# Ordering of the sum-of-squares passes on the Vector and Scalar engines in the fused attention, SwiGLU and embedding trunk

A Trainium2 kernel in raw Bass, reviewed for correctness before it was run.

## The reference

~~~python
import math
import jax, jax.numpy as jnp
from jax import lax
import numpy as np
D_MODEL = 2048
BATCH = 1
SEQ = 256
DEPTH = 1
N_MIXERS = 3
EPS = 1e-6
PLE_DIM = 256
D_FF = -(-8 * D_MODEL // (3 * 256)) * 256
SB_HEAD_DIM = 128
SB_HEADS = D_MODEL // SB_HEAD_DIM
Q_BLOCK = 128
S5_GROUP = 16
S5_GROUPS = D_MODEL // S5_GROUP
S5_STATE = 64
S5_CHUNK = 128
ML_HEADS = 8
ML_QK_DIM = D_MODEL // ML_HEADS // 2
ML_V_DIM = D_MODEL // ML_HEADS
ML_NQK = ML_HEADS * ML_QK_DIM
ML_IN = 2 * ML_NQK + 2 * D_MODEL + 2 * ML_HEADS
ML_CHUNK = 128
N_SB = (DEPTH + 2) // N_MIXERS
N_S5 = (DEPTH + 1) // N_MIXERS
N_ML = DEPTH // N_MIXERS
kernel_name = "hybrid_sb_s5_mlstm_trunk"
def rms_norm(x, g):
    xf = x.astype(jnp.float32)
    y = xf * lax.rsqrt(jnp.mean(xf * xf, axis=-1, keepdims=True) + EPS)
    return (y * g.astype(jnp.float32)).astype(x.dtype)
def split_heads(t, n, d):
    b, l, _ = t.shape
    return t.reshape(b, l, n, d).transpose(0, 2, 1, 3)
def stick_breaking_attention(h, w_in, q_gain, k_gain, w_out):
    bsz, seq, _ = h.shape
    q, k, v = jnp.split(h @ w_in, 3, axis=-1)
    q = rms_norm(split_heads(q, SB_HEADS, SB_HEAD_DIM), q_gain).astype(jnp.float32)
    k = rms_norm(split_heads(k, SB_HEADS, SB_HEAD_DIM), k_gain).astype(jnp.float32)
    v = split_heads(v, SB_HEADS, SB_HEAD_DIM).astype(jnp.float32)
    q = q * (SB_HEAD_DIM ** -0.5)
    nb = seq // Q_BLOCK
    q_blocks = q.reshape(bsz, SB_HEADS, nb, Q_BLOCK, SB_HEAD_DIM).transpose(2, 0, 1, 3, 4)
    key_pos = jnp.arange(seq)
    def block(args):
        qb, b = args
        z = jnp.einsum('bhqd,bhkd->bhqk', qb, k)
        q_pos = b * Q_BLOCK + jnp.arange(Q_BLOCK)
        strict = key_pos[None, :] < q_pos[:, None]
        log_1m = jnp.where(strict, jax.nn.log_sigmoid(-z), 0.0)
        rest = lax.cumsum(log_1m, axis=3, reverse=True) - log_1m
        a = jnp.where(strict, jnp.exp(jax.nn.log_sigmoid(z) + rest), 0.0)
        return jnp.einsum('bhqk,bhkd->bhqd', a, v)
    o = lax.map(block, (q_blocks, jnp.arange(nb)))
    o = o.transpose(1, 0, 3, 2, 4).reshape(bsz, seq, D_MODEL).astype(h.dtype)
    return o @ w_out
def s5_layer(h, w_in, lam_re, lam_im, log_dt, b_re, b_im, c_re, c_im, d_skip, w_glu, w_out):
    bsz, seq, _ = h.shape
    f32 = jnp.float32
    u = (h @ w_in).astype(f32).reshape(bsz, seq, S5_GROUPS, S5_GROUP)
    dt = jnp.exp(log_dt.astype(f32))[:, None]
    lr, li = lam_re.astype(f32), lam_im.astype(f32)
    mag = jnp.exp(lr * dt)
    ar, ai = mag * jnp.cos(li * dt), mag * jnp.sin(li * dt)
    den = lr * lr + li * li
    cr = ((ar - 1.0) * lr + ai * li) / den
    ci = (ai * lr - (ar - 1.0) * li) / den
    br, bi = b_re.astype(f32), b_im.astype(f32)
    bbr = cr[..., None] * br - ci[..., None] * bi
    bbi = cr[..., None] * bi + ci[..., None] * br
    cre, cim, dsk = c_re.astype(f32), c_im.astype(f32), d_skip.astype(f32)
    nc = seq // S5_CHUNK
    u_c = u.reshape(bsz, nc, S5_CHUNK, S5_GROUPS, S5_GROUP).transpose(1, 2, 0, 3, 4)
    a_r = jnp.broadcast_to(ar, (S5_CHUNK, bsz, S5_GROUPS, S5_STATE))
    a_i = jnp.broadcast_to(ai, (S5_CHUNK, bsz, S5_GROUPS, S5_STATE))
    def combine(e1, e2):
        a1r, a1i, x1r, x1i = e1
        a2r, a2i, x2r, x2i = e2
        return (a2r * a1r - a2i * a1i, a2r * a1i + a2i * a1r,
                a2r * x1r - a2i * x1i + x2r, a2r * x1i + a2i * x1r + x2i)
    def chunk_step(carry, uc):
        sr, si = carry
        bur = jnp.einsum('gpc,tbgc->tbgp', bbr, uc)
        bui = jnp.einsum('gpc,tbgc->tbgp', bbi, uc)
        pr, pi, xr, xi = lax.associative_scan(combine, (a_r, a_i, bur, bui), axis=0)
        xr = xr + pr * sr - pi * si
        xi = xi + pr * si + pi * sr
        y = (jnp.einsum('gcp,tbgp->tbgc', cre, xr) - jnp.einsum('gcp,tbgp->tbgc', cim, xi)
             + dsk * uc)
        return (xr[-1], xi[-1]), y
    init = (jnp.zeros((bsz, S5_GROUPS, S5_STATE), f32), jnp.zeros((bsz, S5_GROUPS, S5_STATE), f32))
    _, y = lax.scan(chunk_step, init, u_c)
    y = y.transpose(2, 0, 1, 3, 4).reshape(bsz, seq, D_MODEL).astype(h.dtype)
    g = jax.nn.gelu(y)
    g = g * jax.nn.sigmoid(g @ w_glu)
    return g @ w_out
def mlstm_layer(h, w_in, gate_bias, head_gain, w_out):
    bsz, seq, _ = h.shape
    f32 = jnp.float32
    proj = h @ w_in
    q, k, v, o, gi = jnp.split(proj, [ML_NQK, 2 * ML_NQK, 2 * ML_NQK + D_MODEL, 2 * ML_NQK + 2 * D_MODEL], axis=-1)
    q = split_heads(q, ML_HEADS, ML_QK_DIM).astype(f32)
    k = split_heads(k, ML_HEADS, ML_QK_DIM).astype(f32) * (ML_QK_DIM ** -0.5)
    v = split_heads(v, ML_HEADS, ML_V_DIM).astype(f32)
    gates = gi.astype(f32) + gate_bias.astype(f32)
    i_pre = gates[..., :ML_HEADS].transpose(0, 2, 1)
    log_f = jax.nn.log_sigmoid(gates[..., ML_HEADS:]).transpose(0, 2, 1)
    nc = seq // ML_CHUNK
    def to_chunks(t):
        t = t.reshape(bsz, ML_HEADS, nc, ML_CHUNK, *t.shape[3:])
        return jnp.moveaxis(t, 2, 0)
    causal = jnp.tril(jnp.ones((ML_CHUNK, ML_CHUNK), dtype=bool))
    def step(carry, xs):
        c_st, n_st, m_st = carry
        qc, kc, vc, ic, fc = xs
        bcum = jnp.cumsum(fc, axis=-1)
        dmat = jnp.where(causal, bcum[..., :, None] - bcum[..., None, :] + ic[..., None, :], -jnp.inf)
        inter = bcum + m_st[..., None]
        m_row = jnp.maximum(jnp.max(dmat, axis=-1), inter)
        w = jnp.exp(dmat - m_row[..., None])
        w_inter = jnp.exp(inter - m_row)
        s = jnp.einsum('bhtd,bhsd->bhts', qc, kc) * w
        num = (jnp.einsum('bhts,bhsv->bhtv', s, vc)
               + w_inter[..., None] * jnp.einsum('bhtd,bhdv->bhtv', qc, c_st))
        den = jnp.sum(s, axis=-1) + w_inter * jnp.einsum('bhtd,bhd->bht', qc, n_st)
        h_t = num / jnp.maximum(jnp.abs(den), jnp.exp(-m_row))[..., None]
        b_last = bcum[..., -1]
        dec = b_last[..., None] - bcum + ic
        m_new = jnp.maximum(b_last + m_st, jnp.max(dec, axis=-1))
        wk = jnp.exp(dec - m_new[..., None])
        carry_scale = jnp.exp(b_last + m_st - m_new)
        c_new = carry_scale[..., None, None] * c_st + jnp.einsum('bhsd,bhsv->bhdv', kc * wk[..., None], vc)
        n_new = carry_scale[..., None] * n_st + jnp.einsum('bhs,bhsd->bhd', wk, kc)
        return (c_new, n_new, m_new), h_t
    init = (jnp.zeros((bsz, ML_HEADS, ML_QK_DIM, ML_V_DIM), f32),
            jnp.zeros((bsz, ML_HEADS, ML_QK_DIM), f32),
            jnp.zeros((bsz, ML_HEADS), f32))
    _, hs = lax.scan(step, init, (to_chunks(q), to_chunks(k), to_chunks(v), to_chunks(i_pre), to_chunks(log_f)))
    hs = jnp.moveaxis(hs, 0, 2).reshape(bsz, ML_HEADS, seq, ML_V_DIM).transpose(0, 2, 1, 3)
    hs = rms_norm(hs, head_gain).reshape(bsz, seq, D_MODEL).astype(h.dtype)
    hs = jax.nn.sigmoid(o) * hs
    return hs @ w_out
def swiglu(h, w_gate, w_up, w_down):
    return (jax.nn.silu(h @ w_gate) * (h @ w_up)) @ w_down
def setup_inputs(seed: int = 0) -> dict:
    key = jax.random.key(seed)
    ks = iter(jax.random.split(key, 40))
    def nrm(shape, scale):
        return jax.random.normal(next(ks), shape, jnp.float32) * scale
    D = D_MODEL
    G, P, GS = S5_GROUPS, S5_STATE, S5_GROUP
    n_idx = jnp.arange(P, dtype=jnp.float32)
    f_bias = jnp.linspace(3.0, 6.0, ML_HEADS, dtype=jnp.float32)
    return {
        "x": nrm((BATCH, SEQ, D), 1.0),
        "p": nrm((DEPTH, BATCH, SEQ, PLE_DIM), 1.0),
        "norm_mix": 1.0 + nrm((DEPTH, D), 0.02),
        "norm_ffn": 1.0 + nrm((DEPTH, D), 0.02),
        "sb_w_in": nrm((N_SB, D, 3 * D), D ** -0.5),
        "sb_q_gain": 1.0 + nrm((N_SB, SB_HEAD_DIM), 0.02),
        "sb_k_gain": 1.0 + nrm((N_SB, SB_HEAD_DIM), 0.02),
        "sb_w_out": nrm((N_SB, D, D), D ** -0.5),
        "s5_w_in": nrm((N_S5, D, D), D ** -0.5),
        "s5_lam_re": -0.5 * jnp.exp(nrm((N_S5, G, P), 0.05)),
        "s5_lam_im": math.pi * n_idx + nrm((N_S5, G, P), 0.05),
        "s5_log_dt": jax.random.uniform(next(ks), (N_S5, G), jnp.float32, math.log(1e-3), math.log(1e-1)),
        "s5_b_re": nrm((N_S5, G, P, GS), (2 * GS) ** -0.5),
        "s5_b_im": nrm((N_S5, G, P, GS), (2 * GS) ** -0.5),
        "s5_c_re": nrm((N_S5, G, GS, P), (2 * P) ** -0.5),
        "s5_c_im": nrm((N_S5, G, GS, P), (2 * P) ** -0.5),
        "s5_d": nrm((N_S5, G, GS), 1.0),
        "s5_w_glu": nrm((N_S5, D, D), D ** -0.5),
        "s5_w_out": nrm((N_S5, D, D), D ** -0.5),
        "ml_w_in": nrm((N_ML, D, ML_IN), D ** -0.5),
        "ml_gate_bias": jnp.concatenate([jnp.zeros((ML_HEADS,), jnp.float32), f_bias])[None, :] + nrm((N_ML, 2 * ML_HEADS), 0.1),
        "ml_head_gain": 1.0 + nrm((N_ML, ML_HEADS, ML_V_DIM), 0.02),
        "ml_w_out": nrm((N_ML, D, D), D ** -0.5),
        "ffn_w_gate": nrm((DEPTH, D, D_FF), D ** -0.5),
        "ffn_w_up": nrm((DEPTH, D, D_FF), D ** -0.5),
        "ffn_w_down": nrm((DEPTH, D_FF, D), D_FF ** -0.5),
        "ple_norm": 1.0 + nrm((DEPTH, D), 0.02),
        "ple_w_gate": nrm((DEPTH, D, D), D ** -0.5),
        "ple_w_proj": nrm((DEPTH, PLE_DIM, D), PLE_DIM ** -0.5),
    }
def reference(x, p, norm_mix, norm_ffn, sb_w_in, sb_q_gain, sb_k_gain, sb_w_out,
              s5_w_in, s5_lam_re, s5_lam_im, s5_log_dt, s5_b_re, s5_b_im, s5_c_re, s5_c_im,
              s5_d, s5_w_glu, s5_w_out, ml_w_in, ml_gate_bias, ml_head_gain, ml_w_out,
              ffn_w_gate, ffn_w_up, ffn_w_down, ple_norm, ple_w_gate, ple_w_proj):
    for i in range(DEPTH):
        kind, j = i % N_MIXERS, i // N_MIXERS
        hn = rms_norm(x, norm_mix[i])
        if kind == 0:
            y = stick_breaking_attention(hn, sb_w_in[j], sb_q_gain[j], sb_k_gain[j], sb_w_out[j])
        elif kind == 1:
            y = s5_layer(hn, s5_w_in[j], s5_lam_re[j], s5_lam_im[j], s5_log_dt[j], s5_b_re[j], s5_b_im[j],
                         s5_c_re[j], s5_c_im[j], s5_d[j], s5_w_glu[j], s5_w_out[j])
        else:
            y = mlstm_layer(hn, ml_w_in[j], ml_gate_bias[j], ml_head_gain[j], ml_w_out[j])
        x = x + y
        x = x + swiglu(rms_norm(x, norm_ffn[i]), ffn_w_gate[i], ffn_w_up[i], ffn_w_down[i])
        gate = jax.nn.sigmoid(rms_norm(x, ple_norm[i]) @ ple_w_gate[i])
        x = x + gate * (p[i] @ ple_w_proj[i])
    return x
_drawn_inputs = setup_inputs
def setup_inputs(seed=0):
    import zlib
    import numpy as np
    out = dict(_drawn_inputs(seed))
    spreads = {}
    factors = {'norm_mix': 4.145, 'norm_ffn': 4.869, 'sb_q_gain': 8.0, 'sb_k_gain': 8.0, 'ple_norm': 8.0}
    for name, (base, spread) in spreads.items():
        noise = np.random.default_rng([zlib.crc32(name.encode()), seed]).standard_normal(out[name].shape)
        drawn = base * np.exp(spread * noise) if base else spread * noise
        out[name] = __import__('jax').numpy.asarray(drawn.astype(out[name].dtype))
    for name, factor in factors.items():
        out[name] = (out[name] * factor).astype(out[name].dtype)
    return out
~~~

## The kernel before

This version failed with a data race:

~~~text
RaceCondition: Single-core race (core 0)
WRITE(junk) without proper synchronization with prior op WRITE(junk) which is DVE instruction #5, but this WRITE is only synchronized with DVE instructions through #1.
Prior Instruction I-2664 : DVE TENSOR_TENSOR_REDUCE wait:S[x_loaded0]>=16 out=[dt.float32@junk_set:[[512, 128], [1, 512]], dt.float32@x_ssq_set:[[8, 128], [1, 1]]] in=[dt.float32@x_set:[[4096, 128], [1, 512]], dt.float32@x_set:[[4096, 128], [1, 512]], 0, 1] isa_opcode=174 verify=True op_name=TENSOR_TENSOR_REDUCE rd1_en=True subdim=0 shape=CustomDveShape.TTSS imm2=0.0 row=1 perf_max=0 stateful=False 
Current Instruction I-2671 : DVE TENSOR_TENSOR_REDUCE wait:S[x_loaded0]>=16 out=[dt.float32@junk_set:[[512, 128], [1, 512]], dt.float32@x_ssq_set+1:[[8, 128], [1, 1]]] in=[dt.float32@x_set+2048:[[4096, 128], [1, 512]], dt.float32@x_set+2048:[[4096, 128], [1, 512]], 0, 1] isa_opcode=174 verify=True op_name=TENSOR_TENSOR_REDUCE rd1_en=True subdim=0 shape=CustomDveShape.TTSS imm2=0.0 row=1 perf_max=0 stateful=False 
~~~

Parts that the change does not touch are left out, as marked.

~~~python
from contextlib import ExitStack
import numpy as np
import concourse.bass as bass
from concourse import mybir
F32 = mybir.dt.float32
F32R = mybir.dt.float32r
ACT = mybir.ActivationFunctionType
ALU = mybir.AluOpType
AX_X = mybir.AxisListType.X
P = 128
NT = 512
RING = 4
EPS = 1e-6
MASKED = -1e30
def trunk(nc, x_in, p_in, g_mix, g_ffn, w_in, g_q, g_k, w_o, w_gate, w_up, w_down, g_ple, w_pg, w_pp, out):
    _, SEQ, D = x_in.shape
    TB = SEQ // P
    KD = D // P
    FF = w_gate.shape[1]
    KF = FF // P
    KP = w_pp.shape[0] // P
    HD = g_q.shape[1]
    HEADS = D // HD
    HG = NT // HD
    GROUPS = HEADS // HG
    XN = D // NT
    FN = FF // NT
    CB = NT // P
    assert TB == 2 and HD == P and D % NT == 0 and FF % NT == 0 and KP == 2 and KD == 16 and HG == 4
    D_UNITS = [[2 * i, 2 * i + 1] for i in range(KD // 2)]
    F_UNITS = [[2 * i, 2 * i + 1] for i in range(KF // 2 - 2)] + [[c] for c in range(KF - 4, KF)]
    G_UNITS = [[2 * i, 2 * i + 1] for i in range(5)] + [[c] for c in range(10, KD)]
    DU, FU, EU = len(D_UNITS), len(F_UNITS), len(G_UNITS) + 1
    AU = 3 * DU
    CU = 2 * DU
    B_HEAD = [(t, D_UNITS[u]) for t in range(2) for u in range(6)] + [(t, D_UNITS[u]) for t in range(2) for u in (6, 7)]
    BH = len(B_HEAD)
    B_END = [B_HEAD.index((t, D_UNITS[7])) for t in range(2)]
# ... lines 39 to 45 left out
    TA, TBO = 0, 3 * GROUPS
    TC = TBO + XN
    TD = TC + 2 * FN
    TE = TD + XN
    A_P0, A_P1 = 0, 0
    B_P0, B_P1 = 2 * GROUPS, GROUPS
    C_P0, C_P1 = B_P0 + XN - 1, B_P1 + 1
    D_P0 = C_P0 + FN
    E_P0, E_P1 = D_P0 + XN, C_P1 + FN
    X_ROUNDS = KD // 2 + 1
    B_LEFT = [(0, B_P0 + 1), (1, B_P1 + 1), (0, B_P0 + 2), (0, B_P0 + 3)]
    SETS0 = X_ROUNDS + 4 * GROUPS
    SETS0_T0, SETS0_T1 = (X_ROUNDS + 1) // 2 + 4 * GROUPS, X_ROUNDS // 2
    C_SET, D_SET, E_SET = XN - 1, XN - 1 + FN, XN - 1 + FN + XN
    with ExitStack() as ctx:
        def sb(name, shape, dt=F32, where=ctx):
            return where.enter_context(nc.sbuf_tensor(name, shape, dt))
        def sem(name):
            return ctx.enter_context(nc.semaphore(name))
# ... lines 65 to 73 left out
        MIX, FFN, PLE, QG, KG = 0, KD, 2 * KD, 3 * KD, 3 * KD + 1
# ... lines 75 to 104 left out
        acc = [[ctx.enter_context(nc.psum_tensor(f"acc{i}{tb}", [P, NT], F32)) for tb in range(TB)] for i in range(2)]
        Z = ctx.enter_context(nc.psum_tensor("Z", [P, NT], F32))
        R = ctx.enter_context(nc.psum_tensor("R", [P, NT], F32))
        T = [ctx.enter_context(nc.psum_tensor(f"T{i}", [P, 2, SEQ], F32)) for i in range(2)]
        O = T[1]
# ... lines 110 to 124 left out
        turned_hi = sem("turned_hi")
        x_ssq_ready = sem("x_ssq_ready")
        rstd_ready = sem("rstd_ready")
        pool_step = sem("pool_step")
# ... lines 129 to 147 left out
        out_done = sem("out_done")
        def left(eng, pair, tiles):
            for tb in range(TB):
                eng.wait_ge(acc_free[pair][tb], tiles)
        def rounds_of_set(k):
            return SETS0_T0 + k + 1, SETS0_T1 + k + 1
# ... lines 154 to 191 left out
        def _(pool):
            HALF_MS = TB * HG
# ... lines 194 to 207 left out
                               base=0, pattern=[[0, 2], [1, P]], channel_multiplier=-1).then_inc(consts_ready, 1)
            def inverse_root(r, ms, n, step):
                t = newton[:, 0:n]
                pool.wait_ge(pool_step, step)
                pool.tensor_tensor(r, ms, minus_half[:, 0:n], ALU.pow).then_inc(pool_step, 1)
                pool.wait_ge(pool_step, step + 1)
                pool.tensor_tensor(t, r, r, ALU.mult).then_inc(pool_step, 1)
                pool.wait_ge(pool_step, step + 2)
                pool.tensor_tensor(t, t, ms, ALU.mult).then_inc(pool_step, 1)
                pool.wait_ge(pool_step, step + 3)
                pool.tensor_scalar(t, t, -0.5, 1.5, ALU.mult, ALU.add).then_inc(pool_step, 1)
                pool.wait_ge(pool_step, step + 4)
                pool.tensor_tensor(r, r, t, ALU.mult).then_inc(pool_step, 1)
            NORM_STEPS = 8
            HEAD_STEPS = 9
            def norm(which, step):
                pool.wait_ge(x_ssq_ready, XN * TB * (which + 1))
                pool.tensor_tensor(pair_sum[:, :, :], x_ssq[:, 0:2, :], x_ssq[:, 2:4, :], ALU.add).then_inc(pool_step, 1)
                pool.wait_ge(pool_step, step + 1)
                pool.tensor_tensor(mean_sq[:, :], pair_sum[:, 0, :], pair_sum[:, 1, :], ALU.add).then_inc(pool_step, 1)
                pool.wait_ge(pool_step, step + 2)
                pool.tensor_scalar(mean_sq[:, :], mean_sq[:, :], 1.0 / D, EPS, ALU.mult, ALU.add).then_inc(pool_step, 1)
                inverse_root(rstd[:, :], mean_sq[:, :], TB, step + 3)
                pool.wait_ge(pool_step, step + 8)
                pool.tensor_tensor(rstd2[:, :], rstd[:, :], rstd[:, :], ALU.mult).then_inc(rstd_ready, 1)
            def head_norm(n, scale, step, pair_before, tiles_before):
                pool.wait_ge(head_ssq_ready, n + 1)
                pool.wait_ge(rstd_ready, 1)
                for tb in range(TB):
                    part = slice(tb * HG, (tb + 1) * HG)
                    pool.tensor_scalar(head_ms[:, part], head_ssq[:, part], rstd2[:, tb:tb + 1], 1.0 / HD,
                                       ALU.mult, ALU.mult).then_inc(pool_step, 1)
                pool.wait_ge(pool_step, step + 2)
                pool.tensor_scalar(head_ms[:, :], head_ms[:, :], EPS, 1.0, ALU.add, ALU.mult).then_inc(pool_step, 1)
                inverse_root(head_r[:, :], head_ms[:, :], HALF_MS, step + 3)
                pool.wait_ge(pool_step, step + 8)
                left(pool, pair_before, tiles_before)
                for tb in range(TB):
                    part = slice(tb * HG, (tb + 1) * HG)
                    last = pool.tensor_scalar(head_scale[:, part], head_r[:, part], rstd[:, tb:tb + 1], scale,
                                              ALU.mult, ALU.mult)
                    last.then_inc(pool_step if tb == 0 else head_scale_ready, 1)
            def store_x(t, pair, tiles):
                left(pool, pair, tiles)
                pool.tensor_copy(x[:, :, bass.ts(t, NT)], stage[:, :, :]).then_inc(x_stored, 1)
            norm(0, 0)
            def head_norms(g):
                head_norm(2 * g, HD ** -0.5, NORM_STEPS + 2 * g * HEAD_STEPS, 1, A_P1 + g)
                head_norm(2 * g + 1, 1.0, NORM_STEPS + (2 * g + 1) * HEAD_STEPS, 0, A_P0 + 2 * g + 1)
            for g in range(GROUPS):
                head_norms(g)
            heads_end = NORM_STEPS + 2 * GROUPS * HEAD_STEPS
            for t in range(XN):
                store_x(t, *B_LEFT[t])
            norm(1, heads_end)
            with pool.Fori(0, XN) as t:
                store_x(t, 0, D_P0 + t + 1)
            norm(2, heads_end + NORM_STEPS)
        @block.scalar
        def _(act):
            for j in range(XN):
                act.dma_start(x[:, :, j * NT:(j + 1) * NT],
                              x_in[0, :, j * NT:(j + 1) * NT].rearrange("(t p) n -> p t n", p=P)).then_inc(x_loaded[j], 16)
                if j == 0:
                    for i, g in enumerate((g_mix, g_ffn, g_ple)):
                        act.dma_start(gain_rows[i * KD:(i + 1) * KD, :],
                                      g[0, :].rearrange("(c p) -> c p", p=P)).then_inc(gains_loaded, 16)
                    for i, g in enumerate((g_q, g_k)):
                        act.dma_start(gain_rows[3 * KD + i:3 * KD + i + 1, :], g).then_inc(gains_loaded, 16)
            act.dma_start(p_sb[:, :, :], p_in[0, 0].rearrange("(t p) n -> p t n", p=P)).then_inc(p_loaded, 16)
            def hi(U, u, n):
                act.wait_ge(landed[slot(u)], 16 * (U // RING + 1) if isinstance(U, int) else U * (16 // RING) + 16 - slot(u) * (16 // RING))
                if not isinstance(U, int) or U >= RING:
                    act.wait_ge(unit_used, U - RING + 1)
                act.activation(w_parts[0][:, slot(u), 0:n, :], raw[:, slot(u), 0:n, :], ACT.Copy).then_inc(hi_ready, 1)
            def turn_x(first, gain, rounds, banks):
                for i, (r, b) in enumerate(zip(rounds, banks)):
                    act.wait_ge(T_ready, r + 1)
                    for k in range(2):
                        c = first + 2 * i + k
                        last = act.activation(xT[0][:, c, :], T[b][:, k, :], ACT.Copy, scale=gains[:, gain + c:gain + c + 1])
                    last.then_inc(turned_hi, 1)
            def turn_tile(t, gain, k):
                for b in range(2):
                    act.wait_ge(T_ready, SETS0 + 2 * k + b + 1)
                    for i in range(2):
                        c = t * CB + 2 * b + i
                        last = act.activation(xT[0][:, bass.ds(c, 1), :].rearrange("p a s -> p (a s)"), T[b][:, i, :], ACT.Copy,
                                              scale=gains[:, bass.ds(gain + c, 1)])
                    last.then_inc(turned_hi, 1)
            def square_tile(t, pair, tiles):
                left(act, pair, tiles)
                for tb in range(TB):
                    act.activation(junk[:, :], stage[:, tb, :], ACT.Square,
                                   accum_out=x_ssq[:, bass.ds(t, 1), tb:tb + 1].rearrange("p a b -> p (a b)")).then_inc(x_ssq_ready, 1)
            def square_heads(U, tile, n, pair):
                act.wait_ge(head_ssq_ready, n)
                act.wait_ge(half_done, tile + 1)
                act.activation(squares[:, 0, :], acc[pair][0][:, :], ACT.Square)
                act.wait_ge(unit_used, U + 1)
                act.activation(squares[:, 1, :], acc[pair][1][:, :], ACT.Square).then_inc(squares_ready, 1)
            def turn_heads(to, gain, r, pair_of_heads):
                act.wait_ge(T_ready, X_ROUNDS + r + 1)
                act.activation(to[:, 2 * pair_of_heads:2 * pair_of_heads + 2, :], T[0][:, :, :], ACT.Copy,
                               scale=gains[:, gain:gain + 1]).then_inc(T_free[0], 1)
            def keep_v(g, U):
                for tb in range(TB):
                    if tb == 0:
                        act.wait_ge(half_done, 3 * g + 3)
                    else:
                        act.wait_ge(unit_used, U + 1)
                    act.activation(v[:, tb, :], acc[0][tb][:, :], ACT.Copy, scale=rstd[:, tb:tb + 1]).then_inc(acc_free[0][tb], 1)
            def softplus_of(h):
                act.wait_ge(z_ready, h + 1)
                act.wait_ge(log_1m_ready, h)
                act.wait_ge(log_sig_ready, h)
                act.activation(softplus[:, :], Z[:, 0:3 * P], ACT.Abs).then_inc(act_step, 1)
                act.wait_ge(act_step, 2 * h + 1)
                act.activation(softplus[:, :], softplus[:, :], ACT.Exp, scale=-1.0).then_inc(act_step, 1)
                act.wait_ge(act_step, 2 * h + 2)
                act.activation(softplus[:, :], softplus[:, :], ACT.Ln, bias=1.0).then_inc(softplus_ready, 1)
            def weights_of(h, even):
                act.wait_ge(exponent_ready, h + 1)
                act.activation(weight[even][:, :], weight[even][:, :], ACT.Exp).then_inc(weight_ready, 1)
            def keep_o(h):
                act.wait_ge(o_ready, h + 1)
                act.activation(oT[0][:, bass.ds(h, 1), :].rearrange("p a s -> p (a s)"), O[:, 0, :], ACT.Copy).then_inc(oT_hi_ready, 1)
            def attend(u, g):
                for h in range(HG):
                    if u == 2 * h + 7:
                        weights_of(g * HG + h, h % 2)
                for h in range(HG):
                    if u == 2 * h + 9:
                        keep_o(g * HG + h)
                for h in range(HG):
                    if u == 2 * h + 4:
                        softplus_of(g * HG + h)
            def group(g, first=False):
                U0 = A0 + g * AU
                for u in range(AU):
                    if first and u < DU:
                        act.wait_ge(gains_ready, 1)
                        turn_x(2 * u, MIX, [u], [u % 2])
                    if first and u == DU:
                        act.wait_ge(T_ready, X_ROUNDS)
                        act.activation(pT[0][:, :, :], T[0][:, :, :], ACT.Copy).then_inc(turned_hi, 1)
                    hi(U0 + u, u, 2)
                    if not first:
                        if u == 2:
                            keep_v(g - 1, U0 - 1)
                        attend(u, g - 1)
                    for part, (to, gain) in enumerate(((qT, QG), (kT, KG))):
                        end = (part + 1) * DU - 1
                        if u == end + 3:
                            square_heads(U0 + end, 3 * g + part, 2 * g + part, part)
                        if u == end + 8:
                            turn_heads(to, gain, 4 * g + 2 * part, 0)
                            if part == 1:
                                turn_heads(to, gain, 4 * g + 2 * part + 1, 1)
                        if u == end + 9 and part == 0:
                            turn_heads(to, gain, 4 * g + 1, 1)
            group(0, first=True)
            with act.Fori(1, GROUPS) as g:
                group(g)
            for u, (t, blocks) in enumerate(B_HEAD):
                hi(B0 + u, u, len(blocks))
                if u == 2:
                    keep_v(GROUPS - 1, B0 - 1)
                attend(u, GROUPS - 1)
            for u in range(DU):
                hi(B2 + u, u, 2)
                for t in range(2):
                    end = B_END[t] - BH
                    if u == end + 4:
                        square_tile(t, *B_LEFT[t])
                    if u == end + 6:
                        turn_tile(t, FFN, t)
            for u in range(DU):
                hi(B2 + DU + u, u, 2)
                if u == 3:
                    square_tile(2, *B_LEFT[2])
                if u == 5:
                    turn_tile(2, FFN, 2)
            def turn_hidden(j, k):
                for b in range(2):
                    act.wait_ge(T_ready, SETS0 + 2 * k + b + 1)
                    act.activation(hT[0][:, bass.ds(j * CB + 2 * b, 2), :], T[b][:, :, :], ACT.Copy).then_inc(turned_hi, 1)
            def gate_up(j, first=False):
                U0 = C0 + j * CU
                for u in range(CU):
                    hi(U0 + u, u, 2)
                    if first and u == 3:
                        square_tile(XN - 1, *B_LEFT[XN - 1])
                    if u == 5:
                        if first:
                            turn_tile(XN - 1, FFN, XN - 1)
                        else:
                            turn_hidden(j - 1, C_SET + j)
                    if u == DU + 2:
                        act.wait_ge(rstd_ready, 2)
                        act.wait_ge(T_ready, SETS0 + 2 * (C_SET + j) + 2)
                        act.wait_ge(x_stored, XN)
                        for tb in range(TB):
                            if tb == 0:
                                act.wait_ge(half_done, TC + 2 * j + 1)
                            else:
                                act.wait_ge(unit_used, U0 + DU)
                            act.activation(stage[:, tb, :], acc[0][tb][:, :], ACT.Sigmoid,
                                           scale=rstd[:, tb:tb + 1]).then_inc(sig_ready, 1)
            gate_up(0, first=True)
            with act.Fori(1, FN) as j:
                gate_up(j)
            def down(n, first=False):
                for u in range(FU):
                    hi(D0 + n * FU + u, u, len(F_UNITS[u]))
                    if u == 3 and not first:
                        square_tile(n - 1, 0, D_P0 + n)
                    if u == 5:
                        if first:
                            turn_hidden(FN - 1, D_SET)
                        else:
                            turn_tile(n - 1, PLE, D_SET + n)
            down(0, first=True)
            with act.Fori(1, XN) as n:
                down(n)
            def gate_out(n, U):
                act.wait_ge(rstd_ready, 3)
                act.wait_ge(x_stored, 2 * XN)
                act.wait_ge(T_ready, SETS0 + 2 * E_SET + 2)
                act.wait_ge(x_final, n * TB)
                for tb in range(TB):
                    if tb == 0:
                        act.wait_ge(half_done, TE + 2 * n + 1)
                    else:
                        act.wait_ge(unit_used, U + 1)
                    act.activation(stage[:, tb, :], acc[0][tb][:, :], ACT.Sigmoid,
                                   scale=rstd[:, tb:tb + 1]).then_inc(acc_free[0][tb], 1)
            def store_out(n):
                for tb in range(TB):
                    act.wait_ge(x_final, n * TB + tb + 1)
                    act.dma_start(out[0, tb * P:(tb + 1) * P, :][:, bass.ts(n, NT)],
                                  x[:, tb, bass.ts(n, NT)]).then_inc(out_done, 16)
            def embed(n, first=False):
                U0 = E0 + n * EU
                for u in range(EU):
                    hi(U0 + u, u, len(G_UNITS[u]) if u < EU - 1 else KP)
                    if first and u == 3:
                        square_tile(XN - 1, 0, E_P0)
                    if first and u == 5:
                        turn_tile(XN - 1, PLE, E_SET)
                    if not first and u == 1:
                        gate_out(n - 1, U0 - 2)
                    if not first and u == 5:
                        store_out(n - 1)
            embed(0, first=True)
            with act.Fori(1, XN) as n:
                embed(n)
            gate_out(XN - 1, E0 + XN * EU - 2)
            store_out(XN - 1)
            act.wait_ge(out_done, 16 * XN * TB)
        @block.vector
        def _(dve):
            def lo(U, u, n):
                dve.wait_ge(hi_ready, U + 1)
                dve.tensor_tensor(w_parts[1][:, slot(u), 0:n, :], raw[:, slot(u), 0:n, :],
                                  w_parts[0][:, slot(u), 0:n, :].bitcast(F32), ALU.subtract).then_inc(lo_ready, 1)
            def turn_block(c, gain, b, k):
                return dve.scalar_tensor_tensor(
                    out=xT[1][:, bass.ds(c, 1), :].rearrange("p a s -> p (a s)"), in0=T[b][:, k, :],
                    scalar=gains[:, bass.ds(gain + c, 1)],
                    in1=xT[0][:, bass.ds(c, 1), :].rearrange("p a s -> p (a s)").bitcast(F32),
                    op0=ALU.mult, op1=ALU.subtract)
            def turn_tile(t, gain, k):
                for b in range(2):
                    dve.wait_ge(turned_hi, X_ROUNDS + 2 * k + b + 1)
                    turn_block(t * CB + 2 * b, gain, b, 0)
                    turn_block(t * CB + 2 * b + 1, gain, b, 1).then_inc(T_free[b], 1)
            def sum_heads(n):
                dve.wait_ge(squares_ready, n + 1)
                dve.wait_ge(head_scale_ready, n)
                dve.reduce_sum(head_ssq[:, :], squares[:, :, :].rearrange("p t (h d) -> p (t h) d", d=HD),
                               AX_X).then_inc(head_ssq_ready, 1)
            def norm_heads(n, pair, rounds):
                dve.wait_ge(head_scale_ready, n + 1)
                dve.wait_ge(T_ready, X_ROUNDS + rounds)
                for tb in range(TB):
                    factor = head_scale[:, tb * HG:(tb + 1) * HG].unsqueeze(2).broadcast_to([P, HG, HD])
                    dve.tensor_tensor(normed[:, tb, :].rearrange("p (h d) -> p h d", d=HD),
                                      acc[pair][tb][:, :].rearrange("p (h d) -> p h d", d=HD),
                                      factor, ALU.mult).then_inc(acc_free[pair][tb], 1)
            def log_terms(h, even):
                dve.wait_ge(softplus_ready, h + 1)
                dve.wait_ge(rest_ready, h)
                dve.scalar_tensor_tensor(out=neg_log_1m[:, :], in0=Z[:, 0:3 * P], scalar=0.0, in1=softplus[:, :],
                                         op0=ALU.max, op1=ALU.add).then_inc(dve_step, 1)
                dve.scalar_tensor_tensor(out=weight[even][:, :], in0=Z[:, 0:3 * P], scalar=0.0, in1=softplus[:, :],
                                         op0=ALU.min, op1=ALU.subtract).then_inc(z_free, 1)
                dve.wait_ge(dve_step, h + 1)
                dve.tensor_tensor(diagonals(neg_log_1m), diagonals(neg_log_1m), seen[:, :, :],
                                  ALU.mult).then_inc(log_1m_ready, 1)
                dve.wait_ge(z_free, h + 1)
                dve.tensor_tensor(diagonals(weight[even]), diagonals(weight[even]), unseen[:, :, :],
                                  ALU.add).then_inc(log_sig_ready, 1)
            def exponent(h, even):
                dve.wait_ge(rest_ready, h + 1)
                dve.wait_ge(log_sig_ready, h + 1)
                dve.tensor_tensor(weight[even][:, :], weight[even][:, :], R[:, 0:3 * P], ALU.subtract).then_inc(exponent_ready, 1)
            def keep_o(h):
                dve.wait_ge(oT_hi_ready, h + 1)
                dve.tensor_tensor(oT[1][:, bass.ds(h, 1), :].rearrange("p a s -> p (a s)"), O[:, 0, :],
                                  oT[0][:, bass.ds(h, 1), :].rearrange("p a s -> p (a s)").bitcast(F32),
                                  ALU.subtract).then_inc(oT_ready, 1)
            def attend(u, g):
                for h in range(HG):
                    if u == 2 * h + 6:
                        exponent(g * HG + h, h % 2)
                for h in range(HG):
                    if u == 2 * h + 4:
                        log_terms(g * HG + h, h % 2)
                for h in range(HG):
                    if u == 2 * h + 9:
                        keep_o(g * HG + h)
            def group(g, first=False):
                U0 = A0 + g * AU
                for u in range(AU):
                    if first and u < DU:
                        dve.wait_ge(turned_hi, u + 1)
                        turn_block(2 * u, MIX, u % 2, 0)
                        turn_block(2 * u + 1, MIX, u % 2, 1).then_inc(T_free[u % 2], 1)
                    if first and u == DU:
                        dve.wait_ge(turned_hi, X_ROUNDS)
                        dve.tensor_tensor(pT[1][:, :, :], T[0][:, :, :], pT[0][:, :, :].bitcast(F32),
                                          ALU.subtract).then_inc(T_free[0], 1)
                    lo(U0 + u, u, 2)
                    if first and u < DU:
                        t, tb = u // 2, u % 2
                        dve.wait_ge(x_loaded[t], 16)
                        part = x[:, tb, t * NT:(t + 1) * NT]
                        dve.tensor_tensor_reduce(junk[:, :], part, part, 1.0, 0.0, ALU.mult, ALU.add,
                                                 x_ssq[:, t, tb:tb + 1]).then_inc(x_ssq_ready, 1)
                    if not first:
                        attend(u, g - 1)
                    for part in range(2):
                        end = (part + 1) * DU - 1
                        if u == end + 3:
                            sum_heads(2 * g + part)
                        if u == end + 6:
                            norm_heads(2 * g + part, part, 4 * g + 2 * part)
            dve.wait_ge(gains_turned, 1)
            dve.tensor_copy(gains[:, :], Z[:, 0:3 * KD + 2]).then_inc(gains_ready, 1)
            dve.wait_ge(gains_ready, 1)
            group(0, first=True)
            with dve.Fori(1, GROUPS) as g:
                group(g)
            def add_residual(t, tile, U, pair, k, stores):
                dve.wait_ge(T_ready, SETS0 + 2 * k)
                dve.wait_ge(x_stored, stores)
                dve.wait_ge(x_ssq_ready, (stores + XN) * TB)
                for tb in range(TB):
                    if tb == 0:
                        dve.wait_ge(half_done, tile + 1)
                    else:
                        dve.wait_ge(unit_used, U + 1)
                    dve.tensor_tensor(stage[:, tb, :], acc[pair][tb][:, :], x[:, tb, bass.ts(t, NT)],
                                      ALU.add).then_inc(acc_free[pair][tb], 1)
            for u, (t, blocks) in enumerate(B_HEAD):
                lo(B0 + u, u, len(blocks))
                attend(u, GROUPS - 1)
            for u in range(DU):
                lo(B2 + u, u, 2)
                for t in range(2):
                    end = B_END[t] - BH
                    if u == end + 3:
                        add_residual(t, TBO + t, B2 + end, t, t, t)
                    if u == end + 6:
                        turn_tile(t, FFN, t)
            for u in range(DU):
                lo(B2 + DU + u, u, 2)
                if u == 2:
                    add_residual(2, TBO + 2, B2 + DU - 1, 0, 2, 2)
                if u == 5:
                    turn_tile(2, FFN, 2)
            def turn_hidden(j, k):
                for b in range(2):
                    dve.wait_ge(turned_hi, X_ROUNDS + 2 * k + b + 1)
                    dve.tensor_tensor(hT[1][:, bass.ds(j * CB + 2 * b, 2), :], T[b][:, :, :],
                                      hT[0][:, bass.ds(j * CB + 2 * b, 2), :].bitcast(F32), ALU.subtract).then_inc(T_free[b], 1)
            def times_up(j, U):
                for tb in range(TB):
                    dve.wait_ge(acc_free[0][tb], C_P0 + j + 1)
                    if tb == 0:
                        dve.wait_ge(half_done, TC + 2 * j + 2)
                    else:
                        dve.wait_ge(unit_used, U + 1)
                    dve.tensor_tensor(stage[:, tb, :], stage[:, tb, :], acc[1][tb][:, :], ALU.mult).then_inc(acc_free[1][tb], 1)
            def gate_up(j, first=False):
                U0 = C0 + j * CU
                for u in range(CU):
                    lo(U0 + u, u, 2)
                    if u == 2:
                        if first:
                            add_residual(XN - 1, TBO + XN - 1, C0 - 1, 0, XN - 1, XN - 1)
                        else:
                            times_up(j - 1, U0 - 1)
                    if u == 5:
                        if first:
                            turn_tile(XN - 1, FFN, XN - 1)
                        else:
                            turn_hidden(j - 1, C_SET + j)
                    if u == DU + 2:
                        for tb in range(TB):
                            dve.wait_ge(sig_ready, TB * j + tb + 1)
                            dve.scalar_tensor_tensor(out=stage[:, tb, :], in0=acc[0][tb][:, :], scalar=rstd2[:, tb:tb + 1],
                                                     in1=stage[:, tb, :], op0=ALU.mult, op1=ALU.mult).then_inc(acc_free[0][tb], 1)
            gate_up(0, first=True)
            with dve.Fori(1, FN) as j:
                gate_up(j)
            def down(n, first=False):
                for u in range(FU):
                    lo(D0 + n * FU + u, u, len(F_UNITS[u]))
                    if u == 2:
                        if first:
                            times_up(FN - 1, D0 - 1)
                        else:
                            add_residual(n - 1, TD + n - 1, D0 + n * FU - 1, 0, D_SET + n, XN + n - 1)
                    if u == 5:
                        if first:
                            turn_hidden(FN - 1, D_SET)
# ... lines 636 to 640 left out
            def add_embedding(n, U):
                for tb in range(TB):
                    dve.wait_ge(acc_free[0][tb], E_P0 + n + 1)
                    if tb == 0:
                        dve.wait_ge(half_done, TE + 2 * n + 2)
# ... lines 646 to 668 left out
        def _(pe):
            def products(U, u, parts, blocks, pair, start, stop, before):
                pe.wait_ge(lo_ready, U + 1)
                for tb in range(TB):
                    if start:
                        pe.wait_ge(acc_free[pair][tb], before)
                    for i, c in enumerate(blocks):
                        for n, (a, w) in enumerate(((0, 0), (0, 1), (1, 0))):
                            last = pe.matmul(acc[pair][tb][:, :], parts[a][:, c, tb * P:(tb + 1) * P],
                                             w_parts[w][:, slot(u), i, :],
                                             start=(start and i == 0 and n == 0),
# ... lines 680 to 691 left out
            def turn_stage(k, *stages):
                for pair, tiles in stages:
                    left(pe, pair, tiles)
                turn(0, stage, 0, SETS0_T0 + k)
                turn(1, stage, 2, SETS0_T1 + k)
# ... lines 697 to 762 left out
            for n in range(XN - 2):
                for u in range(DU):
                    if n == 0 and u in (0, 2):
                        turn_stage(u // 2, B_LEFT[u // 2])
                    if n == 1 and u == 2:
                        turn_stage(2, B_LEFT[2])
                    products(B2 + n * DU + u, u, oT, D_UNITS[u], 0, u == 0, u == DU - 1, B_P0 + 1 + n)
            with pe.Fori(0, FN) as j:
# ... lines 771 to 777 left out
            with pe.Fori(0, XN) as n:
                for u in range(FU):
# ... lines 780 to 784 left out
                    if u == 2:
                        turn_stage(D_SET + n, (1, E_P1), (0, D_P0 + n))
                    products(D0 + n * FU + u, u, hT, F_UNITS[u], 0, u == 0, u == FU - 1, D_P0 + n)
            def embed(n, first=False):
                for u in range(EU):
                    U = E0 + n * EU + u
                    if first and u == 2:
                        turn_stage(E_SET, (0, E_P0))
                    if u < EU - 1:
                        if first:
                            t, b = divmod(G_UNITS[u][-1] // 2, 2)
                            pe.wait_ge(T_free[b], rounds_of_set(D_SET + 1 + t)[b])
                        products(U, u, xT, G_UNITS[u], 0, u == 0, u == EU - 2, E_P0 + n)
                    else:
                        products(U, u, pT, list(range(KP)), 1, True, True, E_P1 + n)
# ... lines 800 to 802 left out
_INS = ["x", "p", "norm_mix", "norm_ffn", "sb_w_in", "sb_q_gain", "sb_k_gain", "sb_w_out",
        "ffn_w_gate", "ffn_w_up", "ffn_w_down", "ple_norm", "ple_w_gate", "ple_w_proj"]
_FLAT = ("sb_w_in", "sb_w_out", "ffn_w_gate", "ffn_w_up", "ffn_w_down", "ple_w_gate", "ple_w_proj")
def kernel(**inputs):
# ... lines 807 to 810 left out
    for name in _INS:
# ... lines 812 to 815 left out
        args.append(nc.dram_tensor(f"in_{name}", a.shape, mybir.dt.from_np(a.dtype), kind="ExternalInput").ap())
    out = nc.dram_tensor("out_0", inputs["x"].shape, F32, kind="ExternalOutput").ap()
# ... lines 818 to 821 left out
~~~

## The change

The sums of squares behind the three RMS norms come from instructions whose elementwise result is discarded into one shared scratch tile, `junk`. The change makes each such instruction wait until the previous one has completed. It counts `x_ssq_ready`, which every one of these instructions already increments. The Vector engine waits on the unit index during the first eight units, and `square_tile` takes a new argument `done` giving the number of tiles already squared.

~~~diff
--- before.py
+++ after.py
@@ -294,11 +294,12 @@
                         c = t * CB + 2 * b + i
                         last = act.activation(xT[0][:, bass.ds(c, 1), :].rearrange("p a s -> p (a s)"), T[b][:, i, :], ACT.Copy,
                                               scale=gains[:, bass.ds(gain + c, 1)])
                     last.then_inc(turned_hi, 1)
-            def square_tile(t, pair, tiles):
+            def square_tile(t, pair, tiles, done):
                 left(act, pair, tiles)
                 for tb in range(TB):
+                    act.wait_ge(x_ssq_ready, done * TB + tb)
                     act.activation(junk[:, :], stage[:, tb, :], ACT.Square,
                                    accum_out=x_ssq[:, bass.ds(t, 1), tb:tb + 1].rearrange("p a b -> p (a b)")).then_inc(x_ssq_ready, 1)
             def square_heads(U, tile, n, pair):
                 act.wait_ge(head_ssq_ready, n)
@@ -378,15 +379,15 @@
                 hi(B2 + u, u, 2)
                 for t in range(2):
                     end = B_END[t] - BH
                     if u == end + 4:
-                        square_tile(t, *B_LEFT[t])
+                        square_tile(t, *B_LEFT[t], XN + t)
                     if u == end + 6:
                         turn_tile(t, FFN, t)
             for u in range(DU):
                 hi(B2 + DU + u, u, 2)
                 if u == 3:
-                    square_tile(2, *B_LEFT[2])
+                    square_tile(2, *B_LEFT[2], XN + 2)
                 if u == 5:
                     turn_tile(2, FFN, 2)
             def turn_hidden(j, k):
                 for b in range(2):
@@ -396,9 +397,9 @@
                 U0 = C0 + j * CU
                 for u in range(CU):
                     hi(U0 + u, u, 2)
                     if first and u == 3:
-                        square_tile(XN - 1, *B_LEFT[XN - 1])
+                        square_tile(XN - 1, *B_LEFT[XN - 1], 2 * XN - 1)
                     if u == 5:
                         if first:
                             turn_tile(XN - 1, FFN, XN - 1)
                         else:
@@ -420,9 +421,9 @@
             def down(n, first=False):
                 for u in range(FU):
                     hi(D0 + n * FU + u, u, len(F_UNITS[u]))
                     if u == 3 and not first:
-                        square_tile(n - 1, 0, D_P0 + n)
+                        square_tile(n - 1, 0, D_P0 + n, 2 * XN + n - 1)
                     if u == 5:
                         if first:
                             turn_hidden(FN - 1, D_SET)
                         else:
@@ -451,9 +452,9 @@
                 U0 = E0 + n * EU
                 for u in range(EU):
                     hi(U0 + u, u, len(G_UNITS[u]) if u < EU - 1 else KP)
                     if first and u == 3:
-                        square_tile(XN - 1, 0, E_P0)
+                        square_tile(XN - 1, 0, E_P0, 3 * XN - 1)
                     if first and u == 5:
                         turn_tile(XN - 1, PLE, E_SET)
                     if not first and u == 1:
                         gate_out(n - 1, U0 - 2)
@@ -541,8 +542,9 @@
                     lo(U0 + u, u, 2)
                     if first and u < DU:
                         t, tb = u // 2, u % 2
                         dve.wait_ge(x_loaded[t], 16)
+                        dve.wait_ge(x_ssq_ready, u)
                         part = x[:, tb, t * NT:(t + 1) * NT]
                         dve.tensor_tensor_reduce(junk[:, :], part, part, 1.0, 0.0, ALU.mult, ALU.add,
                                                  x_ssq[:, t, tb:tb + 1]).then_inc(x_ssq_ready, 1)
                     if not first:
~~~

## The check

The check is the build for the chip, then a run in the instruction-level simulator with its race detector on. The run must end, and the outputs must be finite and agree with the reference within bounds. The ways it can end:

A. it passes
B. a data race: two accesses to the same memory (SBUF, PSUM or DRAM) that nothing orders, a PSUM bank conflict among them
C. a semaphore race: a wait that different increments can meet, or an increment or clear that is not ordered with a wait and can change what the wait sees
D. deadlock or hang: instructions wait on each other for ever, whether the build finds the cycle, the simulator stops, or the run times out
E. NaN or inf turns up in an output or on the way
F. wrong values: finite, but they differ from the reference by more than the check allows
G. a read of memory that was never written or still holds another tile's data, or an access out of bounds
H. the build refuses the kernel: no space, an operand or instruction that the hardware rules do not allow, or a check of the builder such as low-precision accumulation
I. the chip stops the program with an error

## The review, before the run

**`junk`, the reported race.** It is written by eight `tensor_tensor_reduce` instructions on the Vector engine, then by `activation(junk[:, :], ...)` in `square_tile` on the Scalar engine. Nothing reads it, so only write-after-write matters. The report shows that program order on one engine is not accepted, which agrees with the Trainium skill's VectorE page, where the DRAIN between instructions is no visibility fence.

- Vector: `dve.wait_ge(x_ssq_ready, u)` stands before reduction `u`, for u = 0..7 (DU = 8). Each reduction increments once, so the count is exactly `u` when its predecessor has completed. It cannot deadlock.
- Scalar: the wait is `done * TB + tb` with XN = 4 and TB = 2.
  - Out-projection tiles 0, 1, 2, 3 pass 4, 5, 6, 7 and wait for 8/9, 10/11, 12/13, 14/15.
  - `down` at n = 1..3 passes `2 * XN + n - 1` = 8, 9, 10 and waits for 16 to 21.
  - `embed` passes 11 and waits for 22/23.
- Every wait equals the number of earlier increments. The first Scalar write waits for 8, so it also follows all the Vector writes.

**`x_ssq_ready` as a semaphore.** Two engines increment it, but no Scalar increment can occur before the eighth Vector one.
- `norm` waits for 8, 16 and 24, which match the totals.
- The increment to 17 follows `act.wait_ge(rstd_ready, 2)`, so it comes after the pool's wait for 16.
- `add_residual` waits for `(stores + XN) * TB`, which is 8, 10, and so on. The next increments need that instruction's own `acc_free`. No ambiguous wait was found.

**`x_ssq`.** Each reduction has its own column. Rewrites in the next norm follow the pool's reads through `rstd_ready` and the chain that leads to the Scalar engine.

**`stage`.** The writers include `add_residual`, the sigmoids and `times_up`. The readers include PE, pool and `square_tile`. `add_residual` waits for `T_ready`, `x_stored` and `x_ssq_ready`. The gate sigmoid waits for `rstd_ready` 2, which covers the Scalar engine's own earlier reads of `stage`.

**Same-engine hazards elsewhere.**
- `softplus` uses `act_step` 2h+1 and 2h+2.
- `neg_log_1m` uses `dve_step` and `rest_ready`.
- `normed` waits for `X_ROUNDS + rounds`.
- `squares` and `head_ssq` wait on each other's semaphores.
- The pool steps add up to 8 per norm and 9 per head norm, matching `NORM_STEPS` and `HEAD_STEPS`.

**Ring of weights.** The unit counts 24, 16, 8, 24 and 12 are multiples of RING = 4. `hi` waits for `unit_used` U-3, and `lo` waits for `hi`.

**PSUM.** Four `acc` banks, `Z`, `R` and two `T` fill the eight banks. Scalar and Vector reads of one bank are chained by `turned_hi`, `squares_ready`, `sig_ready`, `softplus_ready` or `oT_hi_ready`, among others.

**Build.** The new loop expression has the same form as `(stores + XN) * TB`, already used under `Fori`. Zero waits such as `wait_ge(head_scale_ready, 0)` were already built.

**Numerics.** The arithmetic is unchanged. Log-sigmoid is formed stably from `min`, `max` and `Ln(1 + exp(-|z|))`. The 64-fold gain on the scores makes precision matter, and the dtypes of `qT` and `kT` are not shown.

**Least trusted place.** `weight[even]` in `log_terms(h)` overwrites what PE reads for head h-2. The visible waits are `softplus_ready` h+1 (hence `z_ready` h+1) and `rest_ready` h. The Vector `keep_o(h-2)` comes one unit later, at u = 2h+5 against 2h+4. Safety therefore needs PE to issue the value product of h-2 before the scores of h or the rest product of h-1, and that PE code is left out. The old run stopped at the second reduction, so everything later is unproven by it. The surrounding counts are careful enough to favour a correct order.

Chances: A 0.63, B 0.17, C 0.03, D 0.04, E 0.02, F 0.07, G 0.02, H 0.01, I 0.01.

Forecast: A

## The result

The version passed the check.

## Why

The earlier run names the fault that had to go, and the change adds waits to every writer of `junk`. What remained was whether the counts were exact and whether anything later raced.

**`junk` on the Vector engine.** In the report, the first write is the reduction at u = 0. Counted from the gains copy as #1, it follows two `turn_block` instructions and `lo`, which makes it #5. The second write goes to `x_ssq_set+1` and reads `x_set+2048`, so it is u = 1. Its visible wait, `x_loaded0`, says nothing about its predecessor.

Now `dve.wait_ge(x_ssq_ready, u)` asks for exactly the increments of reductions 0 to u-1. With `u + 1` the engine would have waited at u = 0 for an increment that its own next instruction makes, which is a deadlock (not run).

**`junk` on the Scalar engine.** `act.wait_ge(x_ssq_ready, done * TB + tb)` asks for all earlier increments.
- The out-projection tiles pass 4, 5, 6, 7 and wait for 8 to 15.
- `down` at n = 1, 2, 3 passes 8, 9, 10 and waits for 16 to 21.
- The embedding passes 11 and waits for 22 and 23.

The first Scalar write therefore also follows all eight Vector writes. Passing `t` instead of `XN + t` would make the first tile wait for 0 and 1, both long since met. Its second activation would then be unordered against its first. A `done` one too high would wait for an increment that only the blocked engine could make. Neither was run.

**`x_ssq_ready` itself.** Its total is 24, and `norm` waits for 8, 16 and 24. The new instructions only wait and add no increments, so the older waits keep their meaning. `add_residual` waits for `(stores + XN) * TB`, which says that the previous tile's squares have left `stage`.

**`stage` under the gate.** On the first trip `act.wait_ge(rstd_ready, 2)` implies all 16 increments, so the Scalar engine's own reads are over. On later trips that wait is already met. There `act.wait_ge(T_ready, SETS0 + 2 * (C_SET + j) + 2)` does the work: both banks of set C_SET + j, the hidden tile j-1, must have been turned out of `stage`.

**`weight[even]`.** `log_terms(h)` overwrites the tile that PE used for head h-2. The visible waits, `softplus_ready` h+1 and `rest_ready` h, are enough only if PE issues the value product of h-2 first. The detector accepted the order in this run, but the PE lines that give it are left out.

**Numerics.** The change touches no arithmetic, and the outputs met the bounds. The log terms are built from `min`, `max` and `Ln` with `bias=1.0` on a non-positive exponent, so a large score does not overflow there.

**Not settled.** The earlier run stopped at its first race, so it shows nothing about the Scalar pair of `junk` writes without their wait. No run tried the Vector wait alone, so the evidence does not show which of the added Scalar waits the detector requires.

## On a chip

A pass in the simulator leaves open the accuracy of the Scalar engine's functions on silicon: the Trainium skill's ScalarE page gives `exp` a budget of 400 ULP, and the scores carry two gains of about 8. Nothing shown says whether the simulator models those tables, and no chip run is shown.

## The review in hindsight

The forecast was right. The step that decided it was the list of waits: 8 to 15, 16 to 21, 22 and 23 on the Scalar engine and 0 to 7 on the Vector engine, each set against the number of increments made before it. For `junk`, that one count closed both the race and the deadlock. Checking that the old waits of 8, 16 and 24 still meet the same totals, and that no Scalar increment can come before the eighth Vector one, closed the semaphore question.

One step was right but covered only part of the matter. "The gate sigmoid waits for `rstd_ready` 2, which covers the Scalar engine's own earlier reads of `stage`" holds, since those reads all come before the first gate sigmoid. It leaves open the other engines' uses of `stage` on the later trips of `gate_up`, when that wait is already met. Those are ordered through `act.wait_ge(T_ready, SETS0 + 2 * (C_SET + j) + 2)`, which the review did not work out. The conclusion stands.

Its doubt about `weight[even]` was stated as a condition on PE order, which was fair because those lines are left out. It also noted correctly that the earlier run proves nothing past the second reduction.

## What to carry to other kernels

A scratch tile that nobody reads still needs its writes ordered: the earlier run shows two writes from one engine reported as a race. When an existing semaphore is reused to order them, list every increment in sequence, check that they cannot come in another order, and check that each wait equals the number made before it. One less can leave the last predecessor unordered, and one more can block the engine on its own increment. Make the list across all engines that write the tile, because the first write on the second engine must be ordered after those of the first, by this count or by another chain of waits.
